# A change to a kernel

A Trainium2 kernel in raw Bass. Each change is traced through the code before it is run; then its result is given, and at the end why.

## The inputs

From the reference program:

~~~python
D_MODEL = 1024
BATCH = 1
SEQ = 256
DEPTH = 1
SSD_EXPAND = 2
D_INNER = SSD_EXPAND * D_MODEL
SSD_HEAD_DIM = 64
SSD_HEADS = D_INNER // SSD_HEAD_DIM
SSD_GROUPS = 8
SSD_STATE = 128
SSD_CONV = 5
SSD_CHUNK = 128
CONV_DIM = D_INNER + 2 * SSD_GROUPS * SSD_STATE
ATTN_HEAD_DIM = 64
ATTN_Q_HEADS = D_MODEL // ATTN_HEAD_DIM
ATTN_KV_HEADS = 4
ATTN_WIDTH = ATTN_Q_HEADS * ATTN_HEAD_DIM
KV_WIDTH = ATTN_KV_HEADS * ATTN_HEAD_DIM
WINDOW = 128
BLOCK = 128
N_BUCKETS = 32
MAX_DISTANCE = 128
D_FF = 4 * D_MODEL
EPS = 1e-6
IN_SPLITS = (D_INNER, CONV_DIM, 2 * SSD_HEADS, ATTN_WIDTH, KV_WIDTH, KV_WIDTH, 2 * D_MODEL)
N_IN = sum(IN_SPLITS)
GRID_W = 64
N_HEADS = 8
HEAD_DIM = 64
ATTN_WIDTH_2 = N_HEADS * HEAD_DIM
CONV_WIDTH = D_MODEL // 2
CONV_K = 3
WIN_ROWS_MAX = 8
WIN_COLS = 16
Q_COL_BLOCK = 16
KEY_COL_SPAN = 32
D_FF_2 = 4 * D_MODEL
NEG_INF = -1e30
PROJ_SPLITS = [ATTN_WIDTH_2, ATTN_WIDTH_2, ATTN_WIDTH_2, CONV_WIDTH, CONV_WIDTH, CONV_WIDTH, D_MODEL]
def setup_inputs(seed=0):
    out = dict(first_inputs(seed))
    for name, value in second_inputs(seed + 1).items():
        if name != "x":
            out[name + "_2"] = value
    return out
def setup_inputs(seed=0):
    import zlib
    import numpy as np
    out = dict(_drawn_inputs(seed))
    spreads = {}
    factors = {'attn_sink': 8.0,
     'norm1_g_2': 4.884,
     'q_norm_g_2': 64.0,
     'k_norm_g_2': 64.0,
     'norm2_g_2': 35.408,
     'rpb_2': 8.0}
    for name, (base, spread) in spreads.items():
        noise = np.random.default_rng([zlib.crc32(name.encode()), seed]).standard_normal(out[name].shape)
        drawn = base * np.exp(spread * noise) if base else spread * noise
        out[name] = __import__('jax').numpy.asarray(drawn.astype(out[name].dtype))
    for name, factor in factors.items():
        out[name] = (out[name] * factor).astype(out[name].dtype)
    return out
~~~

## The kernel

This version passes the check below. Parts that the changes do not touch are left out, as marked.

~~~python
import math
from contextlib import ExitStack
import concourse.bass as bass
from concourse import mybir
F32 = mybir.dt.float32
F32R = mybir.dt.float32r
I32 = mybir.dt.int32
ALU = mybir.AluOpType
ACT = mybir.ActivationFunctionType
AX_X = mybir.AxisListType.X
P = 128
TOK = 256
# ... lines 13 to 34 left out
GRID_W = 64
XROW2 = TOK + 2
RAW_RING = 3
SPLIT_RING = 3
# ... lines 39 to 44 left out
KV_COLS = 512 + 64
KV_TILES = 3
# ... lines 47 to 74 left out
PARAM_AT = {}
# ... lines 76 to 82 left out
TAPS_AT = {9: 0, 13: 1, 15: 2, 17: 3, 19: 4, 21: 5, 23: 6, 25: 7}
# ... lines 84 to 98 left out
    for name, first, form, count in STRETCHES:
        assert first == len(table)
        before = sum(row[0] == name for row in table)
# ... lines 102 to 110 left out
def build(nc, w_stream, w_kv, x_in, params_in, table_in, onehot_in, gate_bias_in, post_in, rpb_in,
# ... lines 112 to 114 left out
    with ctx:
# ... lines 116 to 126 left out
        def param(name):
            first, width = PARAM_AT[name]
# ... lines 129 to 155 left out
        row_scale = scratch("row_scale", [P, 3, 2])
# ... lines 157 to 238 left out
        ps = ctx.enter_context(nc.psum_tensor("ps", [P, 8, 512], F32))
        def sem(name):
            return ctx.enter_context(nc.semaphore(name))
        landed = [sem(f"piece_landed{i}") for i in range(RAW_RING)]
        hi_ready, lo_ready, piece_done = sem("hi_ready"), sem("lo_ready"), sem("piece_done")
        half_landed, half_lo = sem("half_landed"), sem("half_lo")
        quarter_hi = [sem(f"quarter_hi{i}") for i in range(2)]
        warm_ready = sem("warm_ready")
        filled = [sem(f"bank_filled{b}") for b in range(8)]
        drained = [sem(f"bank_drained{b}") for b in range(8)]
        act_chain, dve_chain = sem("act_chain"), sem("dve_chain")
        x_landed = [sem(f"x_landed{r}") for r in range(RT)]
        first_params_landed, params_landed, rel_landed = (
            sem("first_params_landed"), sem("params_landed"), sem("rel_landed"))
        row_one, rel_saved, bias1_landed = sem("row_one"), sem("rel_saved"), sem("bias1_landed")
        pads_zero, a_ready = sem("pads_zero"), sem("a_ready")
        ssq_ready, meansq_ready, root_ready = sem("ssq_ready"), sem("meansq_ready"), sem("root_ready")
        hn_ready, turned_hi, x_ready = sem("hn_ready"), sem("turned_hi"), sem("x_ready")
        dt_neg, dt_exp, adt_ready, state_scaled = sem("dt_neg"), sem("dt_exp"), sem("adt_ready"), sem("state_scaled")
        negmax_ready, exp_ready, prob_ready, ot_hi_ready = (
            sem("negmax_ready"), sem("exp_ready"), sem("prob_ready"), sem("ot_hi_ready"))
# ... lines 260 to 265 stand in the diff
        ndt_ready = sem("ndt_ready")
        decay_scaled, own_ready, x_state_ready = sem("decay_scaled"), sem("own_ready"), sem("x_state_ready")
        pool_chain = sem("pool_chain")
        adt_wide_ready, cum_hi_ready, tables_ready, cum_s_ready = (
            sem("adt_wide_ready"), sem("cum_hi_ready"), sem("tables_ready"), sem("cum_s_ready"))
        gated, gsq_ready, gmean_ready, groot_ready, y_normed = (
            sem("gated"), sem("gsq_ready"), sem("gmean_ready"), sem("groot_ready"), sem("y_normed"))
        gate_bias_landed, gate_bias_second, gate_bias_rest, gate_ready = (
            sem("gate_bias_landed"), sem("gate_bias_second"), sem("gate_bias_rest"), sem("gate_ready"))
        mixed_ready, post_landed = sem("mixed_ready"), sem("post_landed")
        lows_out, square_ready, ff_hi_ready, ff_ready = (
            sem("lows_out"), sem("square_ready"), sem("ff_hi_ready"), sem("ff_ready"))
        bias2_landed, bias2_masked = sem("bias2_landed"), sem("bias2_masked")
        hsum_ready, hmean_ready, hroot_ready, qk_normed = (
            sem("hsum_ready"), sem("hmean_ready"), sem("hroot_ready"), sem("qk_normed"))
        tap2_ready, conv2_ready, co_hi_ready, co_ready = (
            sem("tap2_ready"), sem("conv2_ready"), sem("co_hi_ready"), sem("co_ready"))
        scale_ready, wide_ready = sem("scale_ready"), sem("wide_ready")
        out_saved = sem("out_saved")
        uses, fills, where = [0] * 8, [0] * 8, {}
        def ready(eng, key):
            eng.wait_ge(*where[key][2])
        def emptied(eng, key):
            eng.wait_ge(drained[where[key][0]], where[key][1] + 1)
        def drain_of(key):
            return drained[where[key][0]], 1
# ... lines 292 to 295 left out
        def _(pe):
# ... lines 297 to 306 left out
            def three(o, act_hi, act_lo, hi, lo, weights_still, first, last):
                pairs = ([(hi, act_hi), (hi, act_lo), (lo, act_hi)] if weights_still
                         else [(act_hi, hi), (act_hi, lo), (act_lo, hi)])
                for n, (still, moving) in enumerate(pairs):
                    ins = pe.matmul(o, still, moving, start=first and n == 0, stop=last and n == 2,
                                    skip_group_check=True)
                return ins
# ... lines 314 to 321 left out
            def stream_hi_first(s):
                name, form, chunk, part, opens, closes = slots[s]
                hi, lo = w_hi[s % SPLIT_RING], w_lo[s % SPLIT_RING]
# ... lines 325 to 357 left out
                if form == "tok":
                    regions = [(h, True, ps[:, bank0 + h, :], slice(h * P, h * P + P), slice(0, 512))
                               for h in range(2)]
                else:
                    regions = [(h, i == 0, ps[:, bank0 + h, i * TOK:i * TOK + TOK], slice(0, TOK),
                                slice((2 * h + i) * P, (2 * h + i) * P + P)) for h in range(2) for i in range(2)]
                def product(o, act, w, kt, tokens, cols, first, last):
                    k, c = 4 * part + kt, slice(kt * 512 + cols.start, kt * 512 + cols.stop)
                    a, b = act[:, k, tokens], w[:, c]
                    return pe.matmul(o, a if form == "tok" else b, b if form == "tok" else a, start=first, stop=last,
                                     skip_group_check=True)
                for kt in range(4):
                    if kt % 2 == 0:
                        pe.wait_ge(turned_hi, turned_first + 2 * part + kt // 2 + 1)
                    for h, lead, o, tokens, cols in regions:
                        product(o, ht_hi, hi, kt, tokens, cols, opens and lead and kt == 0, False)
                        product(o, ht_hi, lo, kt, tokens, cols, False, False)
                emptied(pe, (key, 2 * part)), emptied(pe, (key, 2 * part + 1))
                for h, lead, o, tokens, cols in regions:
                    for kt in range(4):
                        ins = product(o, ht_lo, hi, kt, tokens, cols, False, closes and kt == 3)
# ... lines 379 to 384 left out
            def stream_crossed(s, between=None):
                name, part = slots[s][0], slots[s][3]
                a_hi, a_lo = gathered[name]
                pe.wait_ge(lo_ready, s + 2)
                for r in range(RT):
                    for n in range(2):
                        b = 2 * n + r
                        for t in range(2):
# ... lines 393 to 404 stand in the diff
                            ins.then_inc(*fill_of((name, n, r)))
                where[(name, 1, 1)][2] = (piece_done, s + 2)
            def stream_rows(s, bank0, norm, first_turned):
                name = slots[s][0]
                for r in range(RT):
                    claim((name, 0, r), bank0 + r)
                    tokens = slice(r * P, r * P + P)
                    for part in range(2):
                        pe.wait_ge(lo_ready, s + part + 1)
                        hi, lo = split_home(s + part)
                        pe.wait_ge(turned_hi, first_turned + 2 * r + part + 1)
                        for kt in range(4):
                            for m, w in enumerate((hi, lo)):
# ... lines 418 to 423 left out
                        for kt in range(4):
                            ins = pe.matmul(ps[:, bank0 + r, :], ht_lo[:, 4 * part + kt, tokens],
                                            hi[:, kt * 512:kt * 512 + 512], start=False, stop=part == 1 and kt == 3,
# ... lines 427 to 432 left out
            def stream_first(s):
                hi, lo = w_hi[s], w_lo[s]
# ... lines 435 to 471 left out
            def stream_wide(s, bank_of, together, between=None):
                name, form, chunk, part, opens, closes = slots[s]
                hi, lo = w_hi[s % SPLIT_RING], w_lo[s % SPLIT_RING]
                def cols(kt, i):
# ... lines 476 to 502 left out
            def stream_kv(s):
                part, opens, closes = slots[s][3:]
                hi, lo = w_hi[s % SPLIT_RING], w_lo[s % SPLIT_RING]
                tiles = tiles_of(part)
# ... lines 507 to 530 left out
            def stream(s, between=None):
                name, form, chunk, part, opens, closes = slots[s]
                hi, lo = w_hi[s % SPLIT_RING], w_lo[s % SPLIT_RING]
# ... lines 534 to 546 left out
                if form == "acc":
                    a_hi, a_lo = gathered[name]
                    tiles = [(n, r) for r in range(RT) for n in range(2)] if closes else \
                        [(n, r) for n in range(2) for r in range(RT)]
                    if name in hi_first and part == 0:
# ... lines 552 to 555 left out
                        for n, r in tiles:
                            for kt in range(2):
                                cols = slice(kt * 1024 + n * 512, kt * 1024 + n * 512 + 512)
# ... lines 559 to 562 left out
                        for n, r in tiles:
                            for kt in range(2):
                                cols = slice(kt * 1024 + n * 512, kt * 1024 + n * 512 + 512)
# ... lines 566 to 569 left out
                    for n, r in tiles:
# ... lines 571 to 573 left out
                        for kt in range(2):
                            k = 2 * part + kt
                            cols = slice(kt * 1024 + n * 512, kt * 1024 + n * 512 + 512)
# ... lines 577 to 813 left out
            for s in range(SLOTS):
# ... lines 815 to 823 left out
                if name in ("mo", "mo2"):
                    if name == "mo" and part < 2:
                        emptied(pe, ("ff0", 0)), emptied(pe, ("ff0", 1))
                    else:
                        pe.wait_ge(ff_ready, part - 1 + (part == 14) + (16 if name == "mo2" else 0))
# ... lines 829 to 897 left out
        def _(sp):
            for r in range(RT):
                sp.dma_start(x_first[:, r, :], x_in[r * P:r * P + P, :]).then_inc(x_landed[r], 16)
            sp.dma_start(params[:, 0:FIRST_PARAMS], params_in[:, 0:FIRST_PARAMS]).then_inc(first_params_landed, 16)
            for s in range(SLOTS):
                if s >= RAW_RING:
                    sp.wait_ge(lo_ready, s - RAW_RING + 1)
                if slots[s][0] == "kv":
                    first = KV_TILES * KV_COLS * slots[s][3]
                    sp.dma_start(raw[s % RAW_RING][:, 0:width(s)], w_kv[:, first:first + width(s)]
                                 ).then_inc(landed[s % RAW_RING], 16)
                elif s == 0:
                    for half, done in enumerate((half_landed, landed[0])):
                        sp.dma_start(raw[0][:, half * 1024:half * 1024 + 1024],
                                     bass.AP(tensor=w_stream.tensor, offset=half * P * 1024, ap=[[1024, P], [1, 1024]])
                                     ).then_inc(done, 16)
                else:
                    sp.dma_start(raw[s % RAW_RING][:, :], w_stream[piece_of[s]]).then_inc(
                        landed[s % RAW_RING], 16)
                if s == 1:
# ... lines 918 to 927 stand in the diff
            def link(ins):
                chain[0] += 1
                ins.then_inc(act_chain, 1)
                act.wait_ge(act_chain, chain[0])
            def split_hi(s):
                act.wait_ge(landed[s % RAW_RING], 16 * (s // RAW_RING + 1))
                if s == S_MI + 1:
                    act.wait_ge(piece_done, S_SO + 8)
# ... lines 936 to 950 left out
            def take_root(count, rows=slice(0, RT)):
# ... lines 952 to 967 left out
            def post_squares(name, r, squared, count, between=None):
# ... lines 969 to 1002 left out
            def exps(a, logit, first, sink):
                act.wait_ge(negmax_ready, first + a + 1)
# ... lines 1005 to 1011 left out
            def decay_exps(g, c):
# ... lines 1013 to 1016 left out
                act.activation(decay[g % 2][c][:, :, :], ps[:, 5, :].rearrange("p (h l) -> p h l", h=PER_GROUP),
                               ACT.Exp).then_inc(*drain_of(key))
# ... lines 1019 to 1030 left out
            def prob_out(name, a, half, prob_t):
                key = (name + "p", a, half)
                ready(act, key)
                act.activation(prob_t[a % 2][:, :, 2 * half:2 * half + 2, :],
                               ps[:, 6 + half, :].rearrange("p (j h i) -> p j h i", j=2, h=2),
                               ACT.Copy).then_inc(*drain_of(key))
            def feed_forward(name, c):
                first = 8 * (name == "mi2") + c
                for half in range(2):
                    b = 4 * (c % 2) + 2 * half
                    ready(act, (name, c, 2 * half)), ready(act, (name, c, 2 * half + 1))
                    if c > 1 or name == "mi2":
                        act.wait_ge(ff_ready, 2 * first - 3 + half)
                    act.activation(ff_sum[half][:, :, :], ps[:, b:b + 2, TOK:2 * TOK],
                                   ACT.Copy).then_inc(lows_out, 1)
                for half in range(2):
                    act.wait_ge(square_ready, 2 * first + half - 1)
# ... lines 1048 to 1069 left out
            for s in range(SLOTS):
                if 0 <= s - 28 < GROUPS:
# ... lines 1072 to 1076 left out
                    act.activation(cb[:, :, :], ps[:, 7, 0:2 * P].rearrange("p (c l) -> p c l", c=2),
                                   ACT.Copy).then_inc(*drain_of(key))
# ... lines 1079 to 1093 left out
                if s == 0:
                    ready(act, "rel")
                    act.activation(rel_row[:, :], ps[0:Q_HEADS, 4, :], ACT.Copy).then_inc(*drain_of("rel"))
# ... lines 1097 to 1105 left out
                elif name == "q" and closes:
                    for half in range(2):
                        ready(act, ("q", chunk, half))
                        f = 4 * chunk + 2 * half
                        act.activation(q_t[:, f:f + 2, ::-1],
                                       ps[:, bank(("q", chunk, half)), :].rearrange("p (a b) -> p a b", a=2),
                                       ACT.Copy, scale=HD ** -0.5).then_inc(*drain_of(("q", chunk, half)))
                if name == "kv" and closes:
                    ready(act, ("kv", 0, 0))
                    act.activation(k_t[:, :, :], ps[:, bank(("kv", 0, 0)), :].rearrange("p (a b) -> p a b", a=2),
                                   ACT.Copy).then_inc(*drain_of(("kv", 0, 0)))
                if s == S_KV + 3:
                    act.wait_ge(dt_neg, 1)
                    act.activation(dtw[:, 2], dtw[:, 1], ACT.Exp).then_inc(dt_exp, 1)
                    for r in range(RT):
                        act.activation(v_tok[:, r, :], ps[:, 6 + r, 0:256], ACT.Copy).then_inc(*drain_of(("kv", 0, 1 + r)))
                if 0 <= s - 10 < 8:
                    values_hi(s - 10)
                if s in TURN_AT:
# ... lines 1125 to 1127 left out
                    for r in range(RT):
# ... lines 1129 to 1131 left out
                        act.activation(dest, ps[:, bank(("turn", c, r)), :],
                                       ACT.Copy).then_inc(*drain_of(("turn", c, r)))
                for c in SILU_AT.get(s, ()):
                    conv_active(c)
                if s == 9:
                    ready(act, "sums")
                    act.activation(sums[:, :, :], ps[:, 7, 0:4 * HEADS].rearrange("p (a b) -> p a b", a=4),
                                   ACT.Exp).then_inc(*drain_of("sums"))
                if 0 <= s - 8 < 8:
                    exps(s - 8, logit1, 0, True)
                if name == "xbc" and closes:
# ... lines 1143 to 1150 left out
                    for half in range(2):
                        key = ("xbc", c, half)
                        ready(act, key)
                        act.activation(conv_in[k][:, 2 * half:2 * half + 2, PAD:PAD + TOK],
                                       ps[:, bank(key), :].rearrange("p (a b) -> p a b", a=2),
                                       ACT.Copy).then_inc(*drain_of(key))
# ... lines 1157 to 1210 left out
                if name == "z" and closes:
                    for r in range(RT):
                        key = ("z", chunk, r)
                        ready(act, key)
                        act.activation(zg(r, chunk * 512, 512), ps[:, bank(key), :],
                                       ACT.Silu if chunk == 1 else ACT.Copy).then_inc(*drain_of(key))
# ... lines 1217 to 1256 left out
                if name in ("q2", "k2") and closes:
# ... lines 1258 to 1260 left out
                    for r in range(RT):
# ... lines 1262 to 1268 left out
                        act.activation(ff_tmp[0][:, :], ps[:, bank(key), :],
                                       ACT.Square, scale=scale).then_inc(*drain_of(key))
# ... lines 1271 to 1273 left out
                if name == "v2" and closes:
                    for r in range(RT):
                        ready(act, ("v2", 0, r))
                        act.activation(v2[:, r, :], ps[:, bank(("v2", 0, r)), :],
                                       ACT.Copy, scale=row_scale[:, 0, r:r + 1]).then_inc(*drain_of(("v2", 0, r)))
                if s == 93:
                    for j in range(4):
                        key = ("qk", j)
                        ready(act, key)
                        act.activation(qk2_t[:, 2 * j:2 * j + 2, ::-1 if j < 2 else 1],
                                       ps[:, bank(key), :].rearrange("p (a b) -> p a b", a=2),
                                       ACT.Copy, scale=qk_gain[:, j // 2:j // 2 + 1]).then_inc(*drain_of(key))
# ... lines 1286 to 1294 left out
                if name in ("cb2", "cc2", "ch2") and closes:
                    dest = {"cb2": cb2, "cc2": cc2, "ch2": ch2}[name]
                    for i in range(4):
                        ready(act, (name, 0, i))
                        act.activation(dest[:, i, :, :], ps[:, i, :].rearrange("p (h t) -> p h t", h=2),
                                       ACT.Copy).then_inc(*drain_of((name, 0, i)))
# ... lines 1301 to 1311 left out
                if name == "g2" and closes:
                    for r in range(RT):
# ... lines 1314 to 1318 left out
                        act.activation(gates2[:, r, chunk * 512:chunk * 512 + 512], ps[:, bank(key), :],
                                       ACT.Sigmoid, scale=row_scale[:, 0, r:r + 1]).then_inc(*drain_of(key))
# ... lines 1321 to 1331 left out
        def _(dve):
# ... lines 1333 to 1337 left out
            def split_lo(s):
                dve.wait_ge(hi_ready, s + 1)
                hi, lo = split_home(s)
# ... lines 1341 to 1374 left out
            def turned_lo_gain(name, j, hi, lo, column):
# ... lines 1376 to 1382 left out
                ins.then_inc(*drain_of((name, j)))
            def mix_lo(j):
                for q in range(4):
# ... lines 1386 to 1388 left out
                    dve.tensor_tensor(ht_lo[:, 2 * q:2 * q + 2, :],
                                      ps[:, bank(key), :].rearrange("p (a b) -> p a b", a=2),
                                      ht_hi[:, 2 * q:2 * q + 2, :].bitcast(F32),
                                      ALU.subtract).then_inc(*drain_of(key))
            def post_norm(name, which, r, between=None):
                row = slice(r, r + 1)
                half_first = name == "wo" and r == 1
                def scaled_by_gain(n):
                    cols = slice(n * 512, n * 512 + 512)
                    dve.tensor_tensor(hn[:, r, cols], ps[:, 2 * n + r, :], g_post[:, which, cols],
                                      ALU.mult).then_inc(*drain_of((name, n, r)))
                for n in range(2):
# ... lines 1401 to 1406 left out
                    if name == "mo" and n:
                        link(dve.tensor_tensor(ssq[:, row], ssq[:, row], ssq[:, 2 + r:3 + r], ALU.add))
                        link(dve.tensor_tensor(ssq[:, row], ssq[:, row], row_scale[:, 2, row], ALU.mult))
# ... lines 1410 to 1415 left out
                if name == "mo":
                    link(dve.tensor_tensor(rstd[:, row], rstd[:, row], row_scale[:, 1, row], ALU.mult))
                for n in range(2):
# ... lines 1419 to 1421 left out
                    for at0 in (n * 512, n * 512 + 256):
                        cols = slice(at0, at0 + 256)
                        dve.scalar_tensor_tensor(x[:, r, cols], hn[:, r, cols], rstd[:, row],
                                                 x[:, r, cols], ALU.mult, ALU.add).then_inc(x_ready, 1)
            def norm_rows_lo(j, r):
                for k in range(2):
# ... lines 1428 to 1436 left out
                    ins.then_inc(*drain_of(key))
            def first_squares():
                for r in range(RT):
                    dve.wait_ge(lows_out, r + 1)
                    dve.scalar_tensor_tensor(ff_tmp[r][:, :], ff_tmp[r][:, :], 0.0, ps[:, r, :], ALU.max,
                                             ALU.mult).then_inc(*drain_of(("mi", 0, r)))
            def first_lo():
                for r in range(RT):
                    dve.wait_ge(ff_hi_ready, r + 1)
                    dve.tensor_tensor(ff_lo[:, 0:4, r * P:r * P + P], ps[:, 2 + r, :].rearrange("p (f t) -> p f t", f=4),
                                      ff_hi[:, 0:4, r * P:r * P + P].bitcast(F32),
                                      ALU.subtract).then_inc(*drain_of(("ff0", r)))
            def add_residual(name):
# ... lines 1450 to 1455 stand in the diff
                                                           row_scale[:, 1, r:r + 1], x[:, r, cols],
                                                           ALU.mult, ALU.add)
                        else:
                            ins = dve.tensor_tensor(x[:, r, cols], ps[:, 2 * n + r, :], x[:, r, cols], ALU.add)
                        ins.then_inc(*drain_of((name, n, r)))
            def softmax_sink(a):
                k, r, u = a % 2, a // 4, a % 4
                sink, at0 = param("sink"), P * (1 - r)
# ... lines 1464 to 1467 left out
                for e in range(2):
                    key = ("a1s", a, e)
                    ready(dve, key)
                    for h in range(2):
                        i, head = 2 * e + h, 8 * (u // 2) + 2 * (u % 2) + 4 * e + h
                        ins = dve.tensor_tensor_reduce(logit1[k][:, i, :], ps[:, 4 + e, h * TOK:h * TOK + TOK],
                                                       bias1[:, head, at0:at0 + TOK], 1.0,
                                                       sink[:, 4 * u + i:4 * u + i + 1], ALU.add, ALU.max,
                                                       soft[:, k, 0, i:i + 1])
                    ins.then_inc(*drain_of(key))
                emptied(dve, ("a1s", a, 0)), emptied(dve, ("a1s", a, 1))
                link(dve.tensor_scalar(soft[:, k, 1, :], soft[:, k, 0, :], -1.0, None, ALU.mult))
                dve.tensor_tensor(soft[:, k, 2, :], soft[:, k, 1, :], sink[:, 4 * u:4 * u + 4],
                                  ALU.add).then_inc(negmax_ready, 1)
            def softmax_max(name, a, logit, bias):
# ... lines 1483 to 1485 left out
                for half in range(2):
                    key = (name + "s", a, half)
                    ready(dve, key)
                    dve.scalar_tensor_tensor(logit[k][:, 2 * half:2 * half + 2, :],
                                             ps[:, 4 + half, :].rearrange("p (h j) -> p h j", h=2),
                                             HD ** -0.5, bias(half), ALU.mult,
                                             ALU.add).then_inc(*drain_of(key))
# ... lines 1493 to 1495 left out
            def values_lo(a):
                r, tiles = a // 4, slice(2 * (a % 4), 2 * (a % 4) + 2)
                dve.wait_ge(ot_hi_ready, a + 1)
                dve.tensor_tensor(ot_lo[:, tiles, r * P:r * P + P],
                                  ps[:, 7, 0:2 * P].rearrange("p (h i) -> p h i", h=2),
                                  ot_hi[:, tiles, r * P:r * P + P].bitcast(F32),
                                  ALU.subtract).then_inc(*drain_of(("a1o", a)))
            def softmax_divide(a, logit, first, sink):
                k = a % 2
                dve.wait_ge(exp_ready, first + a + 1)
# ... lines 1506 to 1512 left out
            def softplus():
                dve.wait_ge(dt_exp, 1)
                t, e, z, w, p = dtw[:, 0], dtw[:, 2], dtw[:, 3], dtw[:, 4], dtw[:, 5]
                link(dve.tensor_scalar(w, e, 2.0, None, ALU.add))
# ... lines 1517 to 1520 left out
                for k in range(LOG1P_TERMS - 1, 0, -1):
                    link(dve.scalar_tensor_tensor(p, p, 1.0 / (2 * k + 1), w, ALU.add, ALU.mult))
                link(dve.scalar_tensor_tensor(p, p, 1.0, z, ALU.add, ALU.mult))
                link(dve.tensor_scalar(t, t, 0.0, None, ALU.max))
                link(dve.scalar_tensor_tensor(dt[:, :, :], p, 2.0, t, ALU.mult, ALU.add))
# ... lines 1526 to 1538 left out
            def log_ratio():
                m, z, w = dtw[:, 2], dtw[:, 3], dtw[:, 4]
                link(dve.tensor_scalar(w, m, 1.0, None, ALU.add))
# ... lines 1542 to 1544 left out
            def log_series(terms):
                w, p = dtw[:, 4], dtw[:, 5]
                for k in terms:
                    if k == LOG1P_TERMS:
                        link(dve.tensor_scalar(p, w, 1.0 / (2 * k + 1), None, ALU.mult))
                    else:
                        link(dve.scalar_tensor_tensor(p, p, 1.0 / (2 * k + 1), w, ALU.add, ALU.mult))
            def minus_log():
# ... lines 1553 to 1562 stand in the diff
                            dve.wait_ge(conv_tap0, 4 * c + i + 1)
                        else:
                            dve.wait_ge(dve_chain, done[i])
                        ins = dve.scalar_tensor_tensor(acc_of(c)[:, i, :], conv_in[k][:, i, tap:tap + TOK],
                                                       conv_w[:, tap, f:f + 1], acc_of(c)[:, i, :],
                                                       ALU.mult, ALU.add)
                        if n < 3:
                            chain[0] += 1
                            done[i] = chain[0]
                            ins.then_inc(dve_chain, 1)
                        else:
                            ins.then_inc(conv_tapped, 1)
            def per_head(values, count):
                return values.unsqueeze(2).to_broadcast([P, count, HD])
            def ssd_choose(g, c):
                ready(dve, ("decay", g, c, 0)), ready(dve, ("decay", g, c, 1))
                both = [ps[:, 5 + d, :].rearrange("p (h l) -> p h l", h=PER_GROUP) for d in range(2)]
                dve.copy_predicated(both[0], tri[:, 2].bitcast(I32).unsqueeze(1).to_broadcast([P, PER_GROUP, P]),
                                    both[1]).then_inc(*drain_of(("decay", g, c, 1)))
# ... lines 1582 to 1619 left out
            def ssd_gate(g):
# ... lines 1621 to 1627 left out
                ins.then_inc(*drain_of(("off", g)))
                dve.wait_ge(x_state_ready, 2 * (g + 1))
                dve.wait_ge(skip_ready, g + 1)
                dve.tensor_tensor(own, ps[:, 4, :].rearrange("p (c f) -> p c f", c=2), skipped[g % 2][:, :, :], ALU.add).then_inc(*drain_of(("y", g)))
# ... lines 1632 to 1641 left out
            def gate_bias(chunk):
                for r in range(RT):
# ... lines 1644 to 1646 left out
                    dve.tensor_tensor(v, ps[:, bank(key), :], v, ALU.add).then_inc(*drain_of(key))
            def decay_tables():
                dve.wait_ge(cum_hi_ready, 1)
                dve.tensor_tensor(cum_lo[:, :, :], ps[:, 6, :].rearrange("p (u l) -> p u l", u=4),
                                  cum_hi[:, :, :].bitcast(F32), ALU.subtract).then_inc(*drain_of("cum"))
                link(dve.tensor_scalar(cum_sign[:, :, :], cum_hi[:, :, :].bitcast(F32), quad[:, 0:1], None, ALU.mult))
                emptied(dve, "cum")
                dve.scalar_tensor_tensor(cum[:, :, :], cum_lo[:, :, :], quad[:, 1:2], cum_sign[:, :, :],
                                         ALU.mult, ALU.add).then_inc(cum_ready, 1)
            def feed_forward(name, c):
                first = 8 * (name == "mi2") + c
                for half in range(2):
                    v = ff_sum[half]
                    dve.wait_ge(lows_out, 2 * first + half + 1)
                    for i in range(2):
                        key = (name, c, 2 * half + i)
                        dve.tensor_tensor(v[:, i, :], ps[:, bank(key), 0:TOK], v[:, i, :],
                                          ALU.add).then_inc(*drain_of(key))
# ... lines 1665 to 1667 left out
                for half in range(2):
                    dve.wait_ge(ff_hi_ready, 2 * first + half + 1)
# ... lines 1670 to 1672 left out
            def mix(j, dest, first, second):
                for r in range(RT):
                    for n in range(2):
# ... lines 1676 to 1680 left out
                        dve.tensor_tensor(own, ps[:, 2 * n + r, :], own, ALU.mult).then_inc(*drain_of(key))
                        emptied(dve, key)
                        emptied(dve, (first, n, r))
                        dve.tensor_tensor(a, a, b, ALU.add).then_inc(mixed_ready, 1)
            def gate_first(name, dest, half):
                for r in range(RT):
                    for n in range(2):
                        ready(dve, (name, n, r))
                        v = dest[:, r, half * D + n * 512:half * D + n * 512 + 512]
                        dve.tensor_tensor(v, ps[:, 2 * n + r, :], v, ALU.mult).then_inc(*drain_of((name, n, r)))
# ... lines 1691 to 1693 left out
            for kt in range(2):
                cols = slice(512 * kt, 512 * kt + 512)
                dve.wait_ge(quarter_hi[kt], 1)
                dve.tensor_tensor(w_lo[0][:, cols], raw[0][:, cols], w_hi[0][:, cols].bitcast(F32),
                                  ALU.subtract).then_inc(half_lo, 1)
            dve.wait_ge(first_params_landed, 16)
            for j in range(4):
                turned_lo_gain("norm0", j, ht_hi, ht_lo, lambda f: gain[:, 0, f:f + 1])
                if j == 0:
                    dve.wait_ge(hi_ready, 1)
                    dve.tensor_tensor(w_lo[0][:, 1024:], raw[0][:, 1024:], w_hi[0][:, 1024:].bitcast(F32),
                                      ALU.subtract).then_inc(lo_ready, 1)
            split_lo(1)
# ... lines 1707 to 1713 stand in the diff
                    dve.wait_ge(gate_ready, 1)
                    gate_first("ao", gates, 1)
                if s == LAST_TAPS:
                    conv_taps(7, (2, 3))
                if s + AHEAD < SLOTS and s != S_Q2 - 1 and not late and not 28 <= s < 37:
                    split_lo(s + AHEAD)
                if s == S_Q2 - 2:
# ... lines 1721 to 1724 left out
                if name == "kv" and closes:
                    for r in range(RT):
                        ready(dve, ("kv", 0, 1 + r))
                    link(dve.tensor_tensor(dtw[:, 0], ps[:, 6:8, 256:KV_COLS - 256],
                                           param("dt_bias").unsqueeze(1).to_broadcast([P, RT, 2 * HEADS]), ALU.add))
                    dve.scalar_tensor_tensor(dtw[:, 1], dtw[:, 0], -1.0, dtw[:, 0], ALU.mult,
                                             ALU.min).then_inc(dt_neg, 1)
                if name == "q" and closes and chunk:
                    for half in range(2):
                        dve.wait_ge(later_lows, half + 1)
                        for i in range(2 * half, 2 * half + 2):
                            v = q_t[:, 4 + i, ::-1]
                            dve.scalar_tensor_tensor(v, ps[:, WIDE_Q[i], 0:TOK], HD ** -0.5, v, ALU.mult,
                                                     ALU.add).then_inc(*drain_of(("q", 1, i)))
                if s == S_KV + 3:
                    softplus()
                if 0 <= s - 7 < 8:
                    softmax_sink(s - 7)
# ... lines 1743 to 1749 stand in the diff
                    softmax_divide(s - 8, logit1, 0, True)
                if s == 7:
                    log_exponent()
                if s == 8:
                    log_ratio()
                if s == 11:
                    log_series(range(LOG1P_TERMS, LOG1P_TERMS // 2, -1))
# ... lines 1757 to 1795 left out
                if s == S_MI - 1:
                    dve.wait_ge(post_landed, 48)
                    post_norm("wo", 0, 0)
                    def between():
                        split_lo(S_MI + 1)
                        norm_rows_lo(1, 0)
# ... lines 1802 to 1821 left out
                if s == S_Q2 + 2:
                    ready(dve, "scale")
                    dve.tensor_copy(scale_row[:, 0, :], ps[:, 4, 0:TOK]).then_inc(*drain_of("scale"))
                    emptied(dve, "scale")
                    link(dve.tensor_tensor(scale_row[:, 1, :], scale_row[:, 0, :], scale_row[:, 0, :], ALU.mult))
                if name in ("q2", "k2") and closes:
                    part_of = 0 if name == "q2" else 1
                    for r in range(RT):
                        emptied(dve, (name, 0, r))
                        o = (2 * part_of + r) * HEADS2
                        dve.tensor_reduce(hstat[:, 0, o:o + HEADS2],
                                          ff_tmp[0][:, :].rearrange("p (h d) -> p h d", h=HEADS2), AX_X,
                                          ALU.add).then_inc(hsum_ready, 1)
# ... lines 1835 to 1845 left out
                if 0 <= s - 97 < 4:
# ... lines 1847 to 1849 left out
                    dve.tensor_tensor(o2_lo[:, 2 * g:2 * g + 2, r * P:r * P + P],
                                      ps[:, 7, 0:2 * P].rearrange("p (h i) -> p h i", h=2),
                                      o2_hi[:, 2 * g:2 * g + 2, r * P:r * P + P].bitcast(F32),
                                      ALU.subtract).then_inc(*drain_of(("a2o", a)))
# ... lines 1854 to 1910 left out
        def _(pool):
# ... lines 1912 to 1941 left out
            pool.tensor_scalar(cum_s[0][:, :, :], cum[:, :, :], quad[:, 10:11], quad[:, 18:19],
                               ALU.mult, ALU.add).then_inc(cum_s_ready, 1)
# ... lines 1944 to 1955 left out
            for cols, done in ((slice(512, 1024), gate_bias_second), (slice(1024, 2 * D), gate_bias_rest)):
                for r in range(RT):
                    pool.dma_start(gates[:, r, cols], gate_bias_in[cols].partition_broadcast(P)).then_inc(done, 16)
# ... lines 1959 to 1976 left out
            for r in range(RT):
                v = bias2[:, r, :, :].rearrange("p h (a b) -> p (h a) b", b=GRID_W)
                pool.tensor_tensor(v, v, mask2.unsqueeze(1).to_broadcast([P, 4 * HEADS2, GRID_W]),
                                   ALU.add).then_inc(bias2_masked, 1)
# ... lines 1981 to 1984 left out
def packed(inputs):
# ... lines 1986 to 2020 left out
    first = np.clip(col - 8, 0, GRID_W - 16)[:, None]
    cols = np.arange(GRID_W)[None, :]
# ... lines 2023 to 2067 left out
~~~

## The check

Each version is built for the chip and then run in the instruction-level simulator with its race detector on. The run must end, and the outputs must be finite and agree with the reference within bounds. A version can fail by a data race, a semaphore race, a deadlock, NaN or inf, wrong values, a read of memory that it has not written, or a refusal by the build. The simulator fills memory that was never written with NaN and refuses most reads of bytes that still belong to an earlier tile.

## Change 1, to the kernel above

~~~diff
--- before.py
+++ after.py
@@ -260,6 +260,7 @@
         conv_tap0, conv_tapped, conv_silu, z_first_silu = (
             sem("conv_tap0"), sem("conv_tapped"), sem("conv_silu"), sem("z_first_silu"))
         z_last_silu, skip_ready = sem("z_last_silu"), sem("skip_ready")
+        first_columns, first_updated = sem("first_columns"), sem("first_updated")
         conv_scaled, gated2 = sem("conv_scaled"), sem("gated2")
         later_lows = sem("later_lows")
         cum_ready = sem("cum_ready")
@@ -393,12 +394,18 @@
                             hi, lo = split_home(s + t)
                             if between and (r, n, t) == (1, 1, 1):
                                 between()
-                            for kt in range(2):
-                                k = 2 * (part + t) + kt
-                                cols = slice(kt * 1024 + n * 512, kt * 1024 + n * 512 + 512)
-                                ins = three(ps[:, b, :], a_hi[:, k, r * P:r * P + P],
-                                            a_lo[:, k, r * P:r * P + P], hi[:, cols], lo[:, cols],
-                                            False, False, t == 1 and kt == 1)
+                            halves = 2 if name == "mo2" and b == 3 and t == 1 else 1
+                            width_of = 512 // halves
+                            for q in range(halves):
+                                for kt in range(2):
+                                    k = 2 * (part + t) + kt
+                                    first = kt * 1024 + n * 512 + q * width_of
+                                    cols = slice(first, first + width_of)
+                                    ins = three(ps[:, b, q * width_of:q * width_of + width_of],
+                                                a_hi[:, k, r * P:r * P + P], a_lo[:, k, r * P:r * P + P],
+                                                hi[:, cols], lo[:, cols], False, False, t == 1 and kt == 1)
+                                if q < halves - 1:
+                                    ins.then_inc(first_columns, 1)
                             if b == 3:
                                 ins.then_inc(piece_done, 1)
                         if b < 3:
@@ -918,10 +925,16 @@
                     sp.dma_start(params[:, FIRST_PARAMS:], params_in[:, FIRST_PARAMS:]).then_inc(params_landed, 16)
             for r in range(RT):
                 for n in range(2):
+                    if n and r:
+                        sp.wait_ge(first_updated, 1)
+                        sp.dma_start(out[P:2 * P, 512:768], x[:, 1, 512:768]).then_inc(out_saved, 16)
+                        emptied(sp, ("mo2", 1, 1))
+                        sp.dma_start(out[P:2 * P, 768:1024], x[:, 1, 768:1024]).then_inc(out_saved, 16)
+                        continue
                     emptied(sp, ("mo2", n, r))
                     sp.dma_start(out[r * P:r * P + P, n * 512:n * 512 + 512],
                                  x[:, r, n * 512:n * 512 + 512]).then_inc(out_saved, 16)
-            sp.wait_ge(out_saved, 64)
+            sp.wait_ge(out_saved, 80)
         @block.scalar
         def _(act):
             chain = [0]
@@ -1450,6 +1463,15 @@
                 for r in range(RT):
                     for n in range(2):
                         cols = slice(n * 512, n * 512 + 512)
+                        if name == "mo2" and n and r:
+                            dve.wait_ge(first_columns, 1)
+                            dve.scalar_tensor_tensor(x[:, 1, 512:768], ps[:, 3, 0:256], row_scale[:, 1, 1:2],
+                                                     x[:, 1, 512:768], ALU.mult, ALU.add).then_inc(first_updated, 1)
+                            ready(dve, (name, 1, 1))
+                            ins = dve.scalar_tensor_tensor(x[:, 1, 768:1024], ps[:, 3, 256:512], row_scale[:, 1, 1:2],
+                                                           x[:, 1, 768:1024], ALU.mult, ALU.add)
+                            ins.then_inc(*drain_of((name, 1, 1)))
+                            continue
                         ready(dve, (name, n, r))
                         if name == "mo2":
                             ins = dve.scalar_tensor_tensor(x[:, r, cols], ps[:, 2 * n + r, :],
@@ -1553,10 +1575,12 @@
                 f, z, p = dtw[:, 1], dtw[:, 3], dtw[:, 5]
                 link(dve.scalar_tensor_tensor(p, p, 1.0, z, ALU.add, ALU.mult))
                 dve.scalar_tensor_tensor(ndt[:, :, :], p, -2.0, f, ALU.mult, ALU.add).then_inc(ndt_ready, 1)
-            def conv_taps(c, tiles):
+            def conv_taps(c, tiles, between=None):
                 k = c % 2
                 done = {}
                 for n, tap in enumerate((0, 1, 3, 4)):
+                    if n == 2 and between:
+                        between()
                     for i in tiles:
                         f = 4 * c + i
                         if n == 0:
@@ -1707,7 +1731,7 @@
             for s in range(SLOTS):
                 if 28 <= s <= 36:
                     scan_slot(s)
-                if 0 <= s - 10 < 8:
+                if 0 <= s - 10 < 8 and s != 14:
                     values_lo(s - 10)
                 late = s in (S_WO - 1, S_MI - 1, S_WO2 - 1, S_MI2 - 1)
                 if s == S_SO - 1:
@@ -1743,7 +1767,7 @@
                 if 0 <= s - 8 < 8 and s not in SILU_AT:
                     softmax_divide(s - 8, logit1, 0, True)
                 if s in TAPS_AT:
-                    conv_taps(TAPS_AT[s], (0, 1))
+                    conv_taps(TAPS_AT[s], (0, 1), (lambda: values_lo(4)) if s == 13 else None)
                 if s - 1 in TAPS_AT and s != LAST_TAPS:
                     conv_taps(TAPS_AT[s - 1], (2, 3))
                 if 0 <= s - 8 < 8 and s in SILU_AT:
~~~

### Trace

1. The diff, in order.
   - (a) Two new semaphores, `first_columns` and `first_updated`.
   - (b) `stream_crossed`: for `mo2`, bank 3, t = 1, the 512 columns become two runs of 256. The last matmul of run q = 0 increments `first_columns`.
   - (c) Sync queue: the store of rows 128 to 255, columns 512 to 1023, becomes two DMAs. The first waits on `first_updated`, the second on bank 3's drain. The final wait goes from 64 to 80.
   - (d) `add_residual`: for `mo2`, r = n = 1, the update becomes two halves of `x[:, 1, 512:1024]` from `ps[:, 3, ...]`.
   - (e) `conv_taps` gains `between`, called before tap n = 2.
   - (f) `values_lo(4)` leaves the head of slot 14.
   - (g) It is called instead inside `conv_taps(1, (0, 1), ...)` in slot 13.

2. Names and counts.
   - `first_columns`: one increment, on q = 0 of (r, n, t) = (1, 1, 1), because `halves` is 2 only there and `q < halves - 1` holds once. The last product pair of a region has `t == 1 and kt == 1` as stop, so this is the closing call for `mo2`. DVE waits for 1.
   - `first_updated`: one increment by DVE, one wait by the sync queue for 1.
   - `out_saved`: (0,0), (0,1) and (1,0) give 48, and the two half stores give 32, so 80 in all. This matches `sp.wait_ge(out_saved, 80)`.

3. Do the split matmuls still compute the same columns? At n = 1, kt = 0, q = 0, `first` = 512 and the columns are 512:768. At q = 1 they are 768:1024. At kt = 1 they are 1536:1792 and 1792:2048.
   - The outputs are `ps[:, 3, 0:256]` and `ps[:, 3, 256:512]`.
   - `three` gets first = False, so no matmul here sets the start flag and no written-bits are cleared. Each column still receives both kt and the three products.
   - The moving width is 256 where it was 512, which is legal. `ins` after the q loop is the last matmul of q = 1, and that one increments `piece_done`. The values hold.

4. Does `x` get stored before it is updated? The first store reads `x[:, 1, 512:768]` after `first_updated`, which is attached to the DVE instruction that writes it. The second reads 768:1024 after `emptied(sp, ("mo2", 1, 1))`, whose increment is on the second update. The DRAM ranges 512:768 and 768:1024 are disjoint. Closed.

5. Are the new DVE operands legal? One PSUM tensor input, one [P, 1] scalar in SBUF, one SBUF tensor and an SBUF output: the form of the update it replaces, at half width. All start at partition 0. Closed.

6. When does DVE touch bank 3, and what is TensorE doing then? DVE runs `dve.wait_ge(first_columns, 1)` and then reads `ps[:, 3, 0:256]`.
   - The increment is on the sixth matmul of q = 0 (kt = 0 three products, kt = 1 three products). MATMULs complete in program order, so columns 0:256 are final at that point.
   - The next instructions on the TensorE queue are the six q = 1 matmuls: `ps[:, 3, 256:512]`, partitions 0 to 127.
   - Nothing between the q = 0 increment and these makes TensorE wait for DVE. `between()` is called before the q loop, and no wait stands inside it.

7. Is disjoint columns enough? By bytes, 0:256 against 256:512 do not overlap. But `ps` is `[P, 8, 512]` of F32, so index 3 is one 2 KiB bank and both halves lie in it, in the same four quadrants.
   - The Trainium skill's page on PSUM states that two engines on one bank and quadrant at the same time raise `PSUM_COLLISION`, measured also for disjoint columns of a bank, with colliding reads mostly returning wrong data. It says to guard by bank and quadrant, not by address.
   - Nothing prevents the overlap. The DVE read of 256 columns starts after `first_columns` = 1, exactly when six more matmuls of 256 columns go on into the bank. At 2.4 GHz each takes about 109 ns by the tensor engine page's formula, about 650 ns in all.
   - DVE would escape only if it were still busy with earlier work. Its preceding work is the updates from banks 0, 1 and 2 in the order (0,0), (0,1), (1,0). Bank 1, for (1,0), was complete before bank 3 began, so DVE can be waiting already.

8. Does another wait cover it? `ready(dve, (name, 1, 1))`, which is `piece_done` at `s + 2`, stands after the first read, so it orders only the second half. Before the change this wait preceded every read of bank 3. The change puts the new read ahead of it, and no other printed line orders DVE after the q = 1 matmuls. The access pair is unordered on the bank.

9. Moved `values_lo(4)`: could it deadlock? It waits for `ot_hi_ready` 5, which ScalarE's `values_hi(4)` in its slot 14 should give.
   - DVE then sits in the middle of `conv_taps(1, (0, 1))`, with taps 0 and 1 of tiles 0 and 1 done and taps 3 and 4 still owed.
   - `values_hi(4)` needs the probabilities of a = 4, for which DVE's `softmax_divide(4)` comes in slot 12, earlier.
   - In ScalarE's slot 13, `exps(5)` needs `negmax_ready` 6, from `softmax_sink(5)` in DVE slot 12, also earlier. `split_lo(13 + AHEAD)` stands before the taps in DVE slot 13.
   - If 13 is in `SILU_AT`, `softmax_divide(5)` comes after the taps, and so now after `values_lo(4)`. Whether ScalarE or TensorE needs those probabilities, or the finished taps, before `values_hi(4)` lies in left-out lines. The printed lines show no cycle.

10. Chain numbers and order around the moved call. `values_lo` has no `link`, so `done[i]` stays what taps 0 and 1 recorded, and tap n = 2 still waits for it. `values_lo(3)` runs at the head of slot 13 and `values_lo(5)` in slot 15, so the drains of bank 7 for a1o keep their order 3, 4, 5. Slot 14 is skipped by `s != 14`, so the call is made once. Closed.

11. Weighing. The counts, columns, stores and chain hold. The moved `values_lo(4)` leaves a small unseen risk of a cycle, which would be met earlier. The fault shown by printed lines is in the tail: DVE reads half of bank 3 while TensorE writes the other half, with nothing ordering them by bank. The expected failure is a PSUM bank conflict, reported as a data race.

Verdict before the run: it fails with a data race (chance of passing: 16 in 100).

### Result

The version failed with a data race.

~~~text
PsumBankConflict: PSUM bank conflict (core 0): DVE READ(ps) and the earlier PE WRITE(ps) both use PSUM bank 3, partitions 0-31, and nothing orders them: the earlier instruction is PE instruction #4905 and engine DVE is only synchronized with PE instructions through #4899.
Prior Instruction I-5911 :  PE Matmult out=[dt.float32@ps_set+1792:[[4096, 128], [1, 256]]] in=[dt.float32r@w_hi2_54_set+1792:[[2048, 128], [1, 256]], dt.float32r@ff_lo_132_set+8064:[[8192, 128], [1, 128]]] start_tensor_calc=False stop_tensor_calc=True tile_size=(128, 128) tile_position=(0, 0)  update:S[piece_done]++1
Current Instruction I-9451 : DVE TensorScalarPtr wait:S[first_columns]>=1 out=[dt.float32@x_77_set+1536:[[2048, 128], [1, 256]]] in=[dt.float32@ps_set+1536:[[4096, 128], [1, 256]], dt.float32@row_scale_68_set+3:[[6, 128], [1, 1]], dt.float32@x_77_set+1536:[[2048, 128], [1, 256]]] op0=AluOpType.mult reverse0=False op1=AluOpType.add reverse1=False apply_transpose=False is_tensor_scalar_addr=False is_scalar_tensor_tensor=True is_tensor_tensor_scan=False negate_second_output=False  update:S[first_updated]++1
~~~

## Trying a fix

Steps 6 to 8 found this. DVE's `S[first_columns]>=1` covers PE only through #4899, the last q = 0 matmul; #4905, six later, closes q = 1 and increments `piece_done`. PE must wait for `first_updated` between the runs; this keeps the early half update.

~~~diff
--- before.py
+++ after.py
@@ -407,4 +407,5 @@
                                 if q < halves - 1:
                                     ins.then_inc(first_columns, 1)
+                                    pe.wait_ge(first_updated, 1)
                             if b == 3:
                                 ins.then_inc(piece_done, 1)
~~~

The q = 1 writes now follow the DVE read of bank 3, and `piece_done` still orders the second read after them. DVE's first half needs only `first_columns` and the updates of banks 0 to 2, all filled earlier, so no cycle appears. Counts stay at one increment each, and `first_updated` merely gains a waiter. A fault hidden in the half stores is the small remaining risk. Chance of passing: 93 in 100.

The patched version passed the check.

The pass confirms that PE's wait for `first_updated` orders the first-half read before q = 1, and that the added wait closes no cycle in the simulator; the patched version was not run on a chip. This cures the fault. The first half's update and store still need not wait for the q = 1 matmuls; the overlap of the first-half update with those six matmuls is given up.

## Why change 1 failed

The rule that decides, from the Trainium skill's page on PSUM, is that engines are ordered by bank and quadrant, not by address. Before the change `ready(dve, (name, n, r))`, at n = r = 1, stood before every tail read of bank 3. A chip would be harmed whenever the accesses overlap: the page measured `PSUM_COLLISION`, disjoint columns included, with mostly wrong data for the reader. Not run on a chip here.

The trace in hindsight. The forecast of a data race was right, and steps 6 to 8 decided it.

Step 9 rested on left-out lines, the rest of the ScalarE slots and `SILU_AT`. The patched version keeps `values_lo(4)` inside `conv_taps` and passed, which settles the doubt about a cycle for the simulator. The 650 ns in step 7 is an estimate; no run shows it, and the verdict does not need it.

To carry over. When a change lets an engine read part of a PSUM bank early, check that the read is ordered against every matmul into that whole bank and quadrant, not only those of the columns read: either its wait covers the later ones too, or TensorE waits for the read before it issues them.
